# A change to a kernel

A Trainium2 kernel in Tile for eight cores. Each change is traced through the code before it is run; then its result is given, and at the end why.

## The inputs

From the reference program:

~~~python
D_MODEL = 2048
BATCH = 1
SEQ = 256
DEPTH = 1
GRID_W = 64
CTX_LEN = 256
EPS = 1e-6
MLA_HEADS = 8
MLA_NOPE = 128
MLA_ROPE = 64
MLA_V = 128
MLA_Q_RANK = 512
MLA_KV_RANK = 512
MLA_SCALE = (MLA_NOPE + MLA_ROPE) ** -0.5
ROPE_BASE = 10000.0
NA_HEADS = 4
NA_HEAD_DIM = 128
NA_KH = 8
NA_KW = 16
NA_SCALE = NA_HEAD_DIM ** -0.5
FN_GROUPS = 4
FN_CH = 128
MLA_WIDTH = MLA_HEADS * MLA_V
NA_WIDTH = NA_HEADS * NA_HEAD_DIM
FN_WIDTH = FN_GROUPS * FN_CH
MIX_WIDTH = MLA_WIDTH + NA_WIDTH + FN_WIDTH
IN_SPLITS = (MLA_Q_RANK, MLA_KV_RANK, MLA_ROPE, NA_WIDTH, NA_WIDTH, NA_WIDTH, FN_WIDTH)
IN_COLS = sum(IN_SPLITS)
D_FF = 5632
CONV_W = 3
Q_BLOCK = 128
kernel_name = 'hybrid_mla_natten_fnet_convffn_prefix'
_drawn_inputs = setup_float32
def setup_float32(seed: int = 0) -> dict:
    key = jax.random.key(0)
    ks = jax.random.split(key, 24)
    D = D_MODEL
    def nrm(k, shape, scale):
        return jax.random.normal(k, shape, jnp.float32) * scale
    return {
        'x': nrm(ks[0], (BATCH, SEQ, D), 1.0),
        'c': nrm(ks[1], (BATCH, D), 1.0),
        'ctx': nrm(ks[2], (BATCH, CTX_LEN, D), 1.0),
        'c_ctx': nrm(ks[3], (D,), 1.0),
        'w_mod': nrm(ks[4], (DEPTH, D, 6 * D), D ** -0.5),
        'b_mod': nrm(ks[5], (DEPTH, 6 * D), 0.02),
        'g_attn': 1.0 + nrm(ks[6], (DEPTH, D), 0.02),
        'g_ffn': 1.0 + nrm(ks[7], (DEPTH, D), 0.02),
        'w_in': nrm(ks[8], (DEPTH, D, IN_COLS), D ** -0.5),
        'g_q': 1.0 + nrm(ks[9], (DEPTH, MLA_Q_RANK), 0.02),
        'w_uq': nrm(ks[10], (DEPTH, MLA_Q_RANK, MLA_HEADS * (MLA_NOPE + MLA_ROPE)), MLA_Q_RANK ** -0.5),
        'g_kv': 1.0 + nrm(ks[11], (DEPTH, MLA_KV_RANK), 0.02),
        'w_ukv': nrm(ks[12], (DEPTH, MLA_KV_RANK, MLA_HEADS * (MLA_NOPE + MLA_V)), MLA_KV_RANK ** -0.5),
        'na_rpb': nrm(ks[13], (DEPTH, NA_HEADS, 2 * NA_KH - 1, 2 * NA_KW - 1), 0.1),
        'w_fnet': nrm(ks[14], (DEPTH, FN_GROUPS, FN_CH, FN_CH), FN_CH ** -0.5),
        'w_out': nrm(ks[15], (DEPTH, MIX_WIDTH, D), MIX_WIDTH ** -0.5),
        'w_up': nrm(ks[16], (DEPTH, D, 2 * D_FF), D ** -0.5),
        'conv_w': nrm(ks[17], (DEPTH, CONV_W, 2 * D_FF), CONV_W ** -0.5),
        'conv_b': nrm(ks[18], (DEPTH, 2 * D_FF), 0.02),
        'w_down': nrm(ks[19], (DEPTH, D_FF, D), D_FF ** -0.5),
        'g_final': 1.0 + nrm(ks[20], (D,), 0.02),
    }
def setup_float32(seed=0):
    import zlib
    import numpy as np
    out = dict(_drawn_inputs(seed))
    spreads = {}
    factors = {'g_attn': 8.0,
     'g_ffn': 3.832,
     'g_q': 8.0,
     'g_kv': 8.0,
     'na_rpb': 8.0,
     'conv_b': 4.87,
     'g_final': 2.891}
    for name, (base, spread) in spreads.items():
        noise = np.random.default_rng([zlib.crc32(name.encode()), seed]).standard_normal(out[name].shape)
        drawn = base * np.exp(spread * noise) if base else spread * noise
        out[name] = __import__('jax').numpy.asarray(drawn.astype(out[name].dtype))
    for name, factor in factors.items():
        out[name] = (out[name] * factor).astype(out[name].dtype)
    return out
def setup_inputs():
    return {k: jnp.asarray(v).astype(jnp.bfloat16) for k, v in setup_float32(0).items()}
~~~

## The kernel

This version passes the check below. Parts that the changes do not touch are left out, as marked.

~~~python
import math
import numpy as np
import ml_dtypes
import concourse.bass as bass
from concourse import mybir
from concourse.libnrt import PhysicalAddress, get_dma_mask_from_physical, logical_to_physical_core_id
BF = mybir.dt.bfloat16
F32 = mybir.dt.float32
HF = mybir.dt.float16
U16 = mybir.dt.uint16
ACT = mybir.ActivationFunctionType
OP = mybir.AluOpType
AX = mybir.AxisListType
EPS = 1e-6
MLA_SCALE = (128 + 64) ** -0.5
NA_SCALE = 128 ** -0.5
CORES = ("core_a", "core_b", "hbm")
GROUPS = [list(range(8))]
NEG = -1e30
def input_shard_spec():
    return {
        "x": (None, None, CORES),
        "ctx": (None, None, CORES),
        "w_out": (None, None, CORES),
        "w_down": (None, None, CORES),
        "w_uq": (None, None, CORES),
        "w_ukv": (None, None, CORES),
    }
def _constants():
# ... lines 30 to 36 left out
    J = np.zeros((128, 128))
# ... lines 38 to 43 left out
    C = (np.cos(a2) * s).reshape(2, 128, 2, 128)
    S = (-np.sin(a2) * s).reshape(2, 128, 2, 128)
# ... lines 46 to 60 left out
def kernel(tc, ins, outs):
# ... lines 62 to 68 left out
    V, A, T, G, SP = nc.vector, nc.scalar, nc.tensor, nc.gpsimd, nc.sync
    sync_dep = mybir.DependencyInfo(mybir.DependencyClass.Sync, mybir.DependencyReason.DATA)
    with tc.sbuf_pool(name="ov", bufs=1) as ov, tc.sbuf_pool(name="wt", bufs=1) as wp, tc.sbuf_pool(name="sb", bufs=1) as sb, \
            tc.psum_pool(name="ps", bufs=8) as pp, \
            tc.manual_schedule(engines={mybir.EngineType.PE, mybir.EngineType.DVE, mybir.EngineType.Activation, mybir.EngineType.SP, mybir.EngineType.Pool}):
        def psum(dt=F32):
            return pp.tile([128, 512 if dt == F32 else 1024], dt, tag="bank", name="bank")
        def st(shape, dt, name):
            return sb.tile(shape, dt, name=name)
        stream = []
        def wdma(out_ap, in_ap, after=None, ahead=1150000):
            d = SP.dma_start(out=out_ap, in_=in_ap)
            if after is not None:
                tc.add_manual_dep(d.ins, after.ins.name, sync_dep, reason="exchange first")
            run = in_ap.shape[-1] * 2
            size = 2 * math.prod(in_ap.shape) * (1 if run >= 512 else 2)
            total = 0
            for prev, n in reversed(stream):
                total += n
                if total >= ahead:
                    tc.add_manual_dep(d.ins, prev.ins.name, sync_dep, reason="stream depth")
                    break
            stream.append((d, size))
            return d
        dummy = st([128, 1], F32, "dummy")
        V.memset(dummy[:], 0.0)
        def preload(func, in_ap):
            A.activation(out=dummy[0:in_ap.shape[0], :], in_=in_ap, func=func, scale=0.0)
        pid = SP.partition_id()
        head = pid // 2
        half = pid % 2
        preload(ACT.Silu, dummy[:])
        xc = ov.tile([128, 4, 256], BF, name="xc", offset=72 * 1024)
        A.dma_start(out=xc[:, 0:2, :], in_=ins["x"][0].rearrange("(t p) c -> p t c", p=128))
        A.dma_start(out=xc[:, 2:4, :], in_=ins["ctx"][0].rearrange("(t p) c -> p t c", p=128))
        cc_raw = st([128, 2, 16], BF, "cc_raw")
        A.dma_start(out=cc_raw[:, 0, :], in_=ins["c"][0].rearrange("(p k) -> p k", p=128))
        A.dma_start(out=cc_raw[:, 1, :], in_=ins["c_ctx"].rearrange("(p k) -> p k", p=128))
        big = st([128, 576], BF, "big")
        G.dma_start(out=big[:], in_=t_big[:, :])
        og = ov.tile([128, 8, 256], HF, name="og", offset=0)
        nfg = ov.tile([128, 2, 8, 128], HF, name="nfg", offset=4 * 1024)
        cg = ov.tile([128, 8, 512], HF, name="cg", offset=8 * 1024)
        cst = st([128, 8, 4], F32, "cst")
        sst = st([128, 8, 4], F32, "sst")
        hT = ov.tile([128, 2, 8, 512], HF, name="hT", offset=16 * 1024 + 256)
        krT = st([64, 8, 64], HF, "krT")
        xg = st([128, 8, 520], U16, "xg")
        kvbA = ov.tile([128, 2, 512], HF, name="kvbA", offset=46 * 1024 + 256)
        kvbB = ov.tile([128, 2, 256], HF, name="kvbB", offset=48 * 1024 + 256)
        def open_block(bufs, n):
            cm = tc.collective(replica_groups=GROUPS, shared_outs=bufs, sems=n)
            return cm, cm.__enter__()
        def bcast(cc, i, dst, src, repeat):
            cc.remote_dma_broadcast_einops(dst, src, remote_sem=cc.sems[i], repeat=repeat)
            cc.wait_inc(cc.sems[i], 16, acquire=[dst])
        blk1, cc1 = open_block([og[:], nfg[:], cg[:], cst[:], sst[:], hT[:], krT[:], xg[:], kvbA[:], kvbB[:]], 12)
        prm = st([112, 128], BF, "prm")
        G.dma_start(out=prm[0:96, :], in_=ins["b_mod"][0].rearrange("(k p) -> k p", p=128))
        G.dma_start(out=prm[96:112, :], in_=ins["g_attn"][0].rearrange("(k p) -> k p", p=128))
        prm3 = st([96, 128], BF, "prm3")
        V.memset(prm3[:], 0.0)
        G.dma_start(out=prm3[0:4, :], in_=ins["g_q"][0].rearrange("(k p) -> k p", p=128))
        G.dma_start(out=prm3[4:8, :], in_=ins["g_kv"][0].rearrange("(k p) -> k p", p=128))
        G.dma_start(out=prm3[8:24, :], in_=ins["g_ffn"][0].rearrange("(k p) -> k p", p=128))
        G.dma_start(out=prm3[32:92, 0:31], in_=ins["na_rpb"][0].rearrange("h a b -> (h a) b"))
        ropek = st([64, 2, 64], F32, "ropek")
        ident, cosc, sinc = big[:, 0:128], big[:, 128:256], big[:, 256:384]
        maskc, J = big[:, 384:448], big[:, 448:576]
        vpid = V.partition_id()
        vhalf = vpid % 2
        tpid = T.partition_id()
        wm = ins["w_mod"][0].rearrange("(p k) (ch c) -> p k ch c", p=128, ch=6)
        wmod = {}
        for ch in (0, 1):
            wmod[ch] = ov.tile([128, 16, 256], BF, name=f"wmod{ch}", offset=(56 + 8 * ch) * 1024)
        for ch in (2, 4, 3, 5):
            wmod[ch] = wp.tile([128, 16, 256], BF, name=f"wmod{ch}", tag="wmodl", bufs=3)
        def ld_mod(ch, after=None):
            for kh in range(2):
                wdma(wmod[ch][:, kh * 8:kh * 8 + 8], wm[:, kh * 8:kh * 8 + 8, ch, bass.ds(pid * 256, 256)], after=after)
        ld_mod(1)
        ld_mod(0)
        wi = ins["w_in"][0].rearrange("(k p) c -> p k c", p=128)
        def w_in_tile(name, off, col, n=128):
            w = ov.tile([128, 16, n], BF, name=name, offset=off)
            def half_load(kh, after=None):
                wdma(w[:, kh * 8:kh * 8 + 8, :], wi[:, kh * 8:kh * 8 + 8, col], after=after)
            return w, half_load
        w_low, ld_low = w_in_tile("w_low", 32 * 1024 + 256, bass.ds(pid * 128, 128))
        w_a, ld_a = w_in_tile("w_a", 36 * 1024 + 256, bass.ds(head * 128 + half * 512 + 1600, 128))
        w_b, ld_b = w_in_tile("w_b", 42 * 1024 + 256, bass.ds(head * 128 + half * 1536 + 1088, 128))
        w_kr = ov.tile([128, 16, 64], BF, name="w_kr", offset=40 * 1024 + 256)
        ld_low(0)
        ld_low(1)
        SP.dma_start(out=ropek[:].rearrange("p a b -> p (a b)"), in_=t_own[bass.ds(pid * 64, 64), :])
        sqd = ov.tile([128, 4, 256], BF, name="sqd", offset=78 * 1024)
        ssp = st([128, 4], F32, "ssp")
        for tt in (0, 1):
            V.scalar_tensor_tensor(out=sqd[:, tt], in0=xc[:, tt], scalar=1.0, in1=xc[:, tt], op0=OP.mult, op1=OP.mult,
                                   accum_out=ssp[:, tt:tt + 1])
        for tt in (2, 3):
            A.activation(out=sqd[:, tt], in_=xc[:, tt], func=ACT.Square, accum_out=ssp[:, tt:tt + 1])
        cs = st([128, 16, 2], HF, "cs")
        A.activation(out=cs[:].rearrange("p k v -> p v k"), in_=cc_raw[:], func=ACT.Silu)
        preload(ACT.Sqrt, ssp[:, 2:3])
        identh = st([128, 128], HF, "identh")
        V.tensor_copy(identh[:], ident)
        identf = st([128, 128], F32, "identf")
        V.tensor_copy(identf[:], ident)
# ... lines 179 to 185 left out
        V.memset(epsb[:], EPS)
        def rsqrt_mean(dst, ss, n, shape, name):
            sq_ = st(shape, F32, name + "_sq")
            A.activation(out=sq_[:], in_=ss, func=ACT.Sqrt, bias=epsb[0:shape[0], :], scale=1.0 / n)
            V.reciprocal(out=dst, in_=sq_[:])
        bcast(cc1, 0, sst[:], ssp[:], "R p f -> S p R f")
        w_uq = wp.tile([128, 4, 192], BF, name="w_uq")
        w_ukv = wp.tile([128, 4, 256], BF, name="w_ukv")
        rope = st([128, 2, 2, 64], F32, "rope")
        def mod_cols(p, chs):
            for ch in chs:
                for t in range(2):
                    i = (ch * 2 + t) * 2
                    for k in range(16):
                        T.matmul(p[:, i:i + 2], lhsT=wmod[ch][:, k, t * 128:t * 128 + 128], rhs=cs[:, k, :],
                                 start=k == 0, stop=k == 15)
# ... lines 202 to 205 left out
        def mod0(kh):
            for t in range(2):
                for k in range(kh * 8, kh * 8 + 8):
                    T.matmul(pm0[t][:, 0:2], lhsT=wmod[0][:, k, t * 128:t * 128 + 128], rhs=cs[:, k, :], start=k == 0, stop=k == 15)
        ss0 = st([128, 4], F32, "ss0")
        V.tensor_reduce(out=ss0[:], in_=sst[:].rearrange("p s t -> p t s"), axis=AX.X, op=OP.add)
        rs0 = st([128, 4], F32, "rs0")
        rsqrt_mean(rs0[:], ss0[:], 2048, [128, 4], "rs0")
# ... lines 214 to 219 left out
        xn = ov.tile([128, 4, 256], HF, name="xn", offset=74 * 1024)
        for tt in range(4):
# ... lines 222 to 232 left out
        V.tensor_tensor(out=m1[:, 1], in0=pm1[:, 4:8].rearrange("p (t v) -> p t v", t=2),
                        in1=bown[:, 1, :].unsqueeze(2).to_broadcast([128, 2, 2]), op=OP.add)
        V.scalar_tensor_tensor(out=A1[:], in0=m1[:, 1], scalar=1.0, in1=gao[:].unsqueeze(2).to_broadcast([128, 2, 2]),
                               op0=OP.add, op1=OP.mult)
        mod0(1)
        pxr = psum(BF)
# ... lines 239 to 242 left out
        for t in range(2):
            V.tensor_scalar(out=m1[:, 0, t], in0=pm0[t][:, 0:2], scalar1=bown[:, 0, t:t + 1], scalar2=None, op0=OP.add)
        hown = ov.tile([128, 2, 512], HF, name="hown", offset=76 * 1024)
        for t in range(2):
            hi = V.tensor_scalar(out=hown[:, t, 0:256], in0=pxt[0][:, t * 256:t * 256 + 256], scalar1=A1[:, t, 0:1],
                                 scalar2=m1[:, 0, t, 0:1], op0=OP.mult, op1=OP.add)
            A.activation(out=hown[:, t, 256:512], in_=pxt[1][:, t * 256:t * 256 + 256], func=ACT.Identity,
                         scale=A1[:, t, 1:2], bias=m1[:, 0, t, 1:2])
            bcast(cc1, 1 + t, hT[:, t], hown[:, t], "R p f -> S p R f")
        A.copy(out=xsT[:].rearrange("p t c -> p (t c)"), in_=pxr[:, 0:512])
        def h_all(k):
            return hT[:, k % 2, k // 2, :]
        def h_x(k):
            return hT[:, k % 2, k // 2, 0:256]
        KS = list(range(0, 16, 2)) + list(range(1, 16, 2))
        def proj(out_, w, rhs):
            for k in KS:
                T.matmul(out_, lhsT=w[:, k, :], rhs=rhs(k), start=k == KS[0], stop=k == KS[-1])
        wdma(w_kr[:], wi[:, :, 1024:1088], after=hi)
        ld_a(0)
        ld_a(1)
# ... lines 264 to 266 left out
        rpbT = st([31, 5], BF, "rpbT")
        V.tensor_copy(rpbT[:], prmT3[0:31, bass.ds((vpid // 2) * 15 + 38 - vhalf * 2, 5)])
        gown = st([128, 1], F32, "gown")
        V.tensor_copy(gown[:], prmT3[:, bass.ds(vpid, 1)])
        gfo = st([128, 2], F32, "gfo")
        V.tensor_copy(gfo[:], prmT3[:, bass.ds(vpid * 2 + 8, 2)])
        pb = psum()
        pbv = pb[:, 0:320].rearrange("p (k i) -> p k i", i=5)
        def na_bias(lo, hi_):
            for kc in range(lo, hi_):
                T.matmul(pbv[0:64, kc, :], lhsT=J[0:31, 63 - kc:127 - kc], rhs=rpbT[:], start=True, stop=True)
        na_bias(0, 32)
        pw = psum()
        for _ in range(6):
            T.matmul(pw[:], lhsT=ident, rhs=big[:, 0:512], start=True, stop=True)
        pl = [psum(), psum()]
        for k in KS:
            for v in range(2):
                T.matmul(pl[v][:, 0:256], lhsT=w_low[:, k, :], rhs=h_all(k)[:, v * 256:v * 256 + 256], start=k == KS[0], stop=k == KS[-1])
        low = st([128, 512], HF, "low")
        lst = st([128, 4], F32, "lst")
        lowi = V.tensor_scalar(out=low[:, 0:256], in0=pl[0][:, 0:256], scalar1=gown[:], scalar2=None, op0=OP.mult)
        A.mul(out=low[:, 256:512], in_=pl[1][:, 0:256], mul=gown[:])
        lowsq = st([128, 512], HF, "lowsq")
# ... lines 291 to 293 left out
        def rope_nat(dst, pv, tab, t1, t2):
            V.tensor_tensor(out=t1, in0=pv, in1=tab[0], op=OP.mult)
            sv, rv, tv = [z.rearrange("p t (a b c) -> p t a b c", a=2, b=2) for z in (pv, tab[1], t2)]
            for b in range(2):
                V.tensor_tensor(out=tv[:, :, :, b, :], in0=sv[:, :, :, 1 - b, :], in1=rv[:, :, :, b, :], op=OP.mult)
            V.tensor_tensor(out=dst, in0=t1, in1=t2, op=OP.add)
        pkr = psum()
        for k in KS:
            T.matmul(pkr[0:64, 0:64], lhsT=hT[:, k % 2, k // 2, bass.ds(tpid * 64, 64)], rhs=w_kr[:, k, :],
                     start=k == KS[0], stop=k == KS[-1])
        na_bias(32, 64)
        nab = st([128, 4, 64], BF, "nab")
        pst = psum()
        for tt in range(4):
            T.matmul(pst[:, tt:tt + 1], lhsT=lowsq[:, tt * 128:tt * 128 + 128], rhs=onesh[:, 0:1], start=True, stop=True)
        V.tensor_copy(lst[:], pst[:, 0:4])
        bcast(cc1, 9, cst[:], lst[:], "R p f -> S p R f")
        krn = st([64, 64], HF, "krn")
        kt1 = st([64, 2, 64], F32, "kt1")
        rope_nat(krn[:].unsqueeze(1), pkr[0:64, 0:64].unsqueeze(1), (ropek[:, 0:1, :], ropek[:, 1:2, :]), kt1[:, 0:1, :], kt1[:, 1:2, :])
        for rl_ in range(2):
            V.tensor_tensor(out=nab[rl_ * 64:rl_ * 64 + 64], in0=pbv[0:64, :, 1 - rl_:5 - rl_].rearrange("p k i -> p i k"),
                            in1=maskc[0:64].unsqueeze(1).to_broadcast([64, 4, 64]), op=OP.add)
        w_fn = st([128, 128], BF, "w_fn")
        dft = st([128, 2, 2, 128], BF, "dft")
        wdma(w_ukv[:], ins["w_ukv"][0].rearrange("(k p) c -> p k c", p=128), after=lowi)
        wdma(w_uq[:], ins["w_uq"][0].rearrange("(k p) c -> p k c", p=128))
        wdma(rope[:].rearrange("p a b c -> p (a b c)"), t_rope[:, :])
        ld_b(0)
        ld_b(1)
        wdma(w_fn[:], ins["w_fnet"][0].rearrange("g c d -> (g c) d")[bass.ds(head * 128, 128), :])
        wdma(dft[:].rearrange("p a b c -> p (a b c)"), t_dft.rearrange("h p f -> (h p) f")[bass.ds(half * 128, 128), :])
        w_out = ov.tile([128, 16, 256], BF, name="w_out", offset=101 * 1024)
        wo = ins["w_out"][0].rearrange("(k p) c -> p k c", p=128)
        ld_mod(2)
        for kh in range(2):
            wdma(w_out[:, kh * 8:kh * 8 + 8], wo[:, kh * 8:kh * 8 + 8])
        ld_mod(4)
        ld_mod(3)
        prm2 = st([88, 64], BF, "prm2")
        for r0, src in ((0, ins["conv_w"][0]), (66, ins["conv_b"])):
            n = src.shape[0]
            for g in range(2):
                for v in range(n):
                    SP.dma_start(out=prm2[r0 + v * 22 + g * 11:r0 + v * 22 + g * 11 + 11, :],
                                 in_=src[v, bass.ds(pid * 704 + g * 5632, 704)].rearrange("(k p) -> k p", p=64))
        wu = ins["w_up"][0].rearrange("(k p) c -> p k c", p=128)
        w_up = ov.tile([128, 16, 1408], BF, name="w_up", offset=56 * 1024)
        def ld_up(gv, c0, cn, n, after=None):
            for kh in range(n):
                ks = slice(kh * 16 // n, (kh + 1) * 16 // n)
                wdma(w_up[:, ks, gv * 704 + c0:gv * 704 + c0 + cn],
                     wu[:, ks, bass.ds(pid * 704 + gv * 5632 + c0, cn)], after=after)
        ld_up(0, 0, 256, 2)
        def pair_send(i, buf):
            counts = set()
            for arm in tc.SwitchCoreId([mybir.EngineType.Pool]):
                r = arm.logical % 8
                to = logical_to_physical_core_id(arm.logical - r + (r ^ 1), arm.node_id_4, trn_type="TRN2")
                pa = PhysicalAddress.from_phys(to, node_id=arm.node_id_4)
                mask = get_dma_mask_from_physical(int(arm) % 128, to)
                counts.add(bin(mask).count("1"))
                ap = buf[:, r % 2, :]
                cc1.remote_dma(ap, ap, remote_sem=cc1.sems[i], pid=pa.pnc, routing_id=pa.rid, dma_engine_mask=mask)
            (n,) = counts
            cc1.wait_inc(cc1.sems[i], n, acquire=[buf[:]])
        pa = psum()
        for k in KS[:4]:
            T.matmul(pa[:], lhsT=w_a[:, k, :], rhs=h_all(k), start=k == KS[0], stop=False)
        p = psum(HF)
        T.transpose(p[0:64, 0:64], krn[:], identh[0:64, 0:64])
        krm = st([64, 64], HF, "krm")
        V.tensor_copy(krm[:], p[0:64, 0:64])
        bcast(cc1, 4, krT[:], krm[:], "R p f -> S p R f")
        for k in KS[4:]:
            T.matmul(pa[:], lhsT=w_a[:, k, :], rhs=h_all(k), start=False, stop=k == KS[-1])
        V.tensor_copy(kvbA[:, bass.ds(vhalf, 1), :], pa[:].unsqueeze(1))
        pair_send(10, kvbA)
        krTf = krT[:].rearrange("p r f -> p (r f)")
        na_kT, vT, fT = kvbA[:, 0, :], kvbA[:, 1, :], kvbB[:, 1, :]
        ssq = st([128, 6], F32, "ssq")
        V.tensor_reduce(out=ssq[:, 0:2], in_=cst[:, 0:4, 0:2].rearrange("p s t -> p t s"), axis=AX.X, op=OP.add)
        V.tensor_reduce(out=ssq[:, 2:6], in_=cst[:, 4:8, :].rearrange("p s t -> p t s"), axis=AX.X, op=OP.add)
        rqk = st([128, 6], F32, "rqk")
        rsqrt_mean(rqk[:], ssq[:], 512, [128, 6], "rqk")
        sq_sc = st([128, 2], F32, "sq_sc")
        V.tensor_scalar(out=sq_sc[:], in0=rqk[:, 0:2], scalar1=MLA_SCALE, scalar2=None, op0=OP.mult)
        def softmax_m(ps_in, scale_ap, scale_f, name):
            mx = st([128, 1], F32, name + "mx")
            V.tensor_reduce(out=mx[:], in_=ps_in, axis=AX.X, op=OP.max)
            nb = st([128, 1], F32, name + "nb")
            if scale_ap is not None:
                V.tensor_scalar(out=nb[:], in0=mx[:], scalar1=scale_ap, scalar2=-1.0, op0=OP.mult, op1=OP.mult)
            else:
                V.tensor_scalar(out=nb[:], in0=mx[:], scalar1=-scale_f, scalar2=None, op0=OP.mult)
            return nb
        def softmax_e(ps_in, scale_ap, scale_f, name, nb):
            e = sb.tile([128, 512], HF, name="sme", tag="sme", bufs=3)
            l = st([128, 1], F32, name + "l")
            A.activation(out=e[:], in_=ps_in, func=ACT.Exp, scale=scale_ap if scale_ap is not None else scale_f, bias=nb[:], accum_out=l[:])
            return e, l, name
        def softmax_a(*a):
            return softmax_e(*a, softmax_m(*a))
        def softmax_b(e, l, name):
            rl = st([128, 1], F32, name + "rl")
            V.reciprocal(out=rl[:], in_=l[:])
            pn = sb.tile([128, 512], HF, name="smp", tag="smp", bufs=2)
            V.tensor_scalar(out=pn[:], in0=e[:], scalar1=rl[:], scalar2=None, op0=OP.mult)
            return pn
        def p_transpose(pn, dstT, eng):
            ptp = psum(HF)
            for kt in range(4):
                T.transpose(ptp[:, kt * 128:kt * 128 + 128], pn[:, kt * 128:kt * 128 + 128], identh[:])
            src = ptp[:, 0:512].rearrange("p (k c) -> p k c", k=4)
            if eng is A:
                A.copy(out=dstT, in_=src)
            else:
                V.tensor_copy(dstT, src)
        kvn = st([128, 4, 256], HF, "kvn")
        for tp in range(2):
# ... lines 414 to 425 left out
        for tt in range(2):
# ... lines 427 to 430 left out
        for tt in range(4):
            T.transpose(ptk[:, tt * 128:tt * 128 + 128], kvn[:, tt, 0:128], identh[:])
        kT = st([128, 512], HF, "kT")
        A.copy(out=kT[:], in_=ptk[:, 0:512])
        preload(ACT.Exp, rqk[:, 0:1])
        qn = st([128, 2, 192], HF, "qn")
        V.tensor_copy(qn[:, :, 0:128], pv[:, :, 0:128])
        qt1 = st([128, 2, 64], F32, "qt1")
        qt2 = st([128, 2, 64], F32, "qt2")
        rope_nat(qn[:, :, 128:192], pv[:, :, 128:192], (rope[:, 0], rope[:, 1]), qt1[:], qt2[:])
        pqf = psum()
        for k in KS[:8]:
            T.matmul(pqf[:, 0:256], lhsT=w_b[:, k, :], rhs=h_x(k), start=k == KS[0], stop=False)
        ptq = psum(HF)
        for tt in range(2):
            T.transpose(ptq[:, tt * 128:tt * 128 + 128], qn[:, tt, 0:128], identh[:])
        for tt in range(2):
            T.transpose(ptq[0:64, 256 + tt * 128:256 + tt * 128 + 128], qn[:, tt, 128:192], identh[:])
        qT = st([128, 256], HF, "qT")
        qrT = st([64, 256], HF, "qrT")
        V.tensor_copy(qT[:], ptq[:, 0:256])
        V.tensor_copy(qrT[:], ptq[0:64, 256:512])
        pms = []
        for tt in range(2):
            p = psum()
            T.matmul(p[:], lhsT=qT[:, tt * 128:tt * 128 + 128], rhs=kT[:], start=True, stop=False)
            T.matmul(p[:], lhsT=qrT[:, tt * 128:tt * 128 + 128], rhs=krTf, start=False, stop=True)
            pms.append(p)
        for k in KS[8:]:
            T.matmul(pqf[:, 0:256], lhsT=w_b[:, k, :], rhs=h_x(k), start=False, stop=k == KS[-1])
        mla_s = [softmax_a(pms[tt][:], sq_sc[:, tt:tt + 1], None, f"mla{tt}") for tt in range(2)]
        V.tensor_copy(kvbB[:, bass.ds(vhalf, 1), :], pqf[:, 0:256].unsqueeze(1))
        pair_send(11, kvbB)
        ptv = psum(HF)
        for tt in range(4):
            T.transpose(ptv[:, tt * 128:tt * 128 + 128], vT[:, tt * 128:tt * 128 + 128], identh[:])
        p = psum()
        T.matmul(p[:, 0:128], lhsT=cosc, rhs=w_fn[:], start=True, stop=True)
        T.matmul(p[:, 128:256], lhsT=sinc, rhs=w_fn[:], start=True, stop=True)
        gfn = st([128, 256], HF, "gfn")
        A.copy(out=gfn[:], in_=p[:, 0:256])
        pT = st([128, 4, 256], HF, "pT")
        po = psum()
        omsg = st([128, 256], HF, "omsg")
        for tt in range(2):
            mp = softmax_b(*mla_s[tt])
            p_transpose(mp, pT[:, :, tt * 128:tt * 128 + 128], V)
            for kt in range(4):
                T.matmul(po[:, tt * 128:tt * 128 + 128], lhsT=kvn[:, kt, 128:256], rhs=pT[:, kt, tt * 128:tt * 128 + 128],
                         start=kt == 0, stop=kt == 3)
        A.copy(out=omsg[:], in_=po[:, 0:256])
        bcast(cc1, 6, og[:], omsg[:], "R p f -> S p R f")
        na_v = st([128, 4, 128], HF, "na_v")
        V.tensor_copy(na_v[:].rearrange("p a b -> p (a b)"), ptv[:, 0:512])
        na_qT = st([128, 128], HF, "na_qT")
        V.tensor_scalar(out=na_qT[:], in0=kvbB[:, 0, bass.ds(vhalf * 128, 128)], scalar1=NA_SCALE, scalar2=None, op0=OP.mult)
        pn = psum()
        T.matmul(pn[:, 0:256], lhsT=ident, rhs=nab[:].rearrange("p a k -> p (a k)"), start=True, stop=False)
        T.matmul(pn[:, 0:256], lhsT=na_qT[:], rhs=na_kT[:, 0:256], start=False, stop=True)
        T.matmul(pn[:, 256:512], lhsT=na_qT[:], rhs=na_kT[:, 256:512], start=True, stop=True)
        p = psum()
        for lb in range(2):
            T.matmul(p[:, lb * 256:lb * 256 + 256], lhsT=fT[:, lb * 128:lb * 128 + 128], rhs=gfn[:], start=True, stop=True)
        na_m = softmax_m(pn[:], None, 1.0, "na")
        na_s = softmax_e(pn[:], None, 1.0, "na", na_m)
        Hf = st([128, 2, 2, 128], HF, "Hf")
        A.copy(out=Hf[:].rearrange("p a b c -> p (a b c)"), in_=p[:])
        na_p = softmax_b(*na_s)
        pm2 = psum()
        mod_cols(pm2, (2,))
        npT = st([128, 4, 128], HF, "npT")
        p_transpose(na_p, npT[:], V)
        po2 = psum()
        for i, (lb, c) in enumerate([(0, 0), (1, 0), (0, 1), (1, 1)]):
            T.matmul(po2[:, 128:256], lhsT=Hf[:, lb, c, :], rhs=dft[:, c, lb, :], start=i == 0, stop=i == 3)
        for kt in range(4):
            T.matmul(po2[:, 0:128], lhsT=na_v[:, kt, :], rhs=npT[:, kt, :], start=kt == 0, stop=kt == 3)
        nfmsg = st([128, 2, 128], HF, "nfmsg")
        V.tensor_copy(nfmsg[:].rearrange("p a b -> p (a b)"), po2[:, 0:256])
        bcast(cc1, 5, nfg[:], nfmsg[:], "R p a f -> S p a R f")
        pm2v = pm2[:, 8:20].rearrange("p (a b) -> p a b", b=2)[:, :, 0]
        m2 = st([128, 6], F32, "m2")
        A2 = st([128, 2], F32, "A2")
        x1T = st([128, 2, 256], F32, "x1T")
        x1sq = st([128, 2, 256], HF, "x1sq")
        xmsg = st([128, 520], U16, "xmsg")
        xmb = xmsg[:, 0:516].bitcast(BF)
        px = [psum(), psum()]
        for kq in range(2):
            if kq == 1:
                mod_cols(pm2, (4, 3))
            for t in range(2):
                for kt in range(kq * 8, kq * 8 + 8):
                    if kt < 8:
                        rhs = og[:, kt, :]
                    else:
                        a, h = (kt - 8) // 4, (kt - 8) % 4
                        rhs = nfg[:, a, 2 * h:2 * h + 2, :]
                    T.matmul(px[t][:, 0:256], lhsT=w_out[:, kt, t * 128:t * 128 + 128], rhs=rhs, start=kt == 0, stop=kt == 15)
        V.tensor_tensor(out=m2[:, 0:2], in0=pm2v[:, 0:2], in1=bown[:, 2, :], op=OP.add)
        V.tensor_tensor(out=m2[:, 2:4], in0=pm2v[:, 2:4], in1=bown[:, 3, :], op=OP.add)
        V.tensor_tensor(out=m2[:, 4:6], in0=pm2v[:, 4:6], in1=bown[:, 4, :], op=OP.add)
        V.scalar_tensor_tensor(out=A2[:], in0=m2[:, 4:6], scalar=1.0, in1=gfo[:], op0=OP.add, op1=OP.mult)
        for t in range(2):
            V.tensor_copy(xmb[:, t * 258 + 256:t * 258 + 258], m2[:, 2 + t:3 + t].to_broadcast([128, 2]))
        ps1 = psum()
        for t in range(2):
            V.scalar_tensor_tensor(out=x1T[:, t, :], in0=px[t][:, 0:256], scalar=m2[:, t:t + 1], in1=xsT[:, t, :],
                                   op0=OP.mult, op1=OP.add)
            A.activation(out=x1sq[:, t, :], in_=x1T[:, t, :], func=ACT.Square)
            xi = V.tensor_scalar(out=xmb[:, t * 258:t * 258 + 256], in0=x1T[:, t, :], scalar1=A2[:, t:t + 1], scalar2=None, op0=OP.mult)
            if t == 0:
                bcast(cc1, 7, xg[:, :, 0:258], xmsg[:, 0:258], "R p f -> S p R f")
                ld_up(1, 0, 256, 2, after=xi)
        for tt in range(2):
            for t in range(2):
                T.matmul(ps1[:, tt:tt + 1], lhsT=x1sq[:, t, tt * 128:tt * 128 + 128], rhs=onesh[:, 0:1], start=t == 0, stop=t == 1)
        V.tensor_copy(xmsg[:, 516:520].bitcast(F32), ps1[:, 0:2])
        bcast(cc1, 8, xg[:, :, 258:520], xmsg[:, 258:520], "R p f -> S p R f")
        xgv = xg[:, :, 0:516].bitcast(BF).rearrange("p r (t c) -> p r t c", t=2)
        xgst = xg[:, :, 516:520].bitcast(F32)
        for gv in range(2):
            ld_up(gv, 256, 448, 4)
        wd = ins["w_down"][0].rearrange("(s q) c -> s q c", q=704)
        w_dn = ov.tile([128, 5, 8, 256], BF, name="w_dn", offset=24 * 1024)
        w_dh = ov.tile([64, 8, 256], BF, name="w_dh", offset=44 * 1024)
        for j in range(5):
            wdma(w_dn[:, j], wd[:, j * 128:j * 128 + 128, :].rearrange("s p c -> p s c"))
        wdma(w_dh[:], wd[:, 640:704, :].rearrange("s p c -> p s c"))
        wdma(wmod[5][:], wm[:, :, 5, bass.ds(pid * 256, 256)])
        gfr = st([1, 256], BF, "gfr")
        SP.dma_start(out=gfr[:], in_=ins["g_final"].rearrange("(a c) -> a c", a=1)[:, bass.ds(pid * 256, 256)])
        ss1 = st([128, 2], F32, "ss1")
        V.tensor_reduce(out=ss1[:], in_=xgst.rearrange("p s t -> p t s"), axis=AX.X, op=OP.add)
        rs1 = st([128, 2], F32, "rs1")
        rsqrt_mean(rs1[:], ss1[:], 2048, [128, 2], "rs1")
        preload(ACT.Silu, rs1[:, 0:1])
        dg = st([128, 2, 128], F32, "dg")
        for tt in range(2):
            V.tensor_scalar(out=dg[:, tt, :], in0=identf[:], scalar1=rs1[:, tt:tt + 1], scalar2=None, op0=OP.mult)
        blk1.__exit__(None, None, None)
        w_mix = ov.tile([128, 16, 128], BF, name="w_mix", offset=48 * 1024)
        actg = ov.tile([128, 5, 8, 256], BF, name="actg", offset=0 * 1024)
        acth = ov.tile([64, 8, 256], BF, name="acth", offset=20 * 1024)
        ygt = [ov.tile([128, 8, 258], U16, name=f"yg{tt}", offset=101 * 1024 + tt * 4128) for tt in range(2)]
        blk2, cc2 = open_block([actg[:], acth[:], ygt[0][:], ygt[1][:]], 8)
        rsb = st([128, 256], F32, "rsb")
        def up_mm(j):
            p = psum()
            for i in range(16):
                k = 2 * (i % 8) + i // 8
                if j < 5:
                    w = w_up[:, k, j * 128:j * 128 + 128]
                elif j < 10:
                    w = w_up[:, k, 704 + (j - 5) * 128:704 + (j - 4) * 128]
                else:
                    w = w_mix[:, k, :]
                T.matmul(p[:, 0:257], lhsT=w, rhs=xgv[:, k // 2, k % 2, 0:257], start=i == 0, stop=i == 15)
            return p
        def up_a(j, p):
            P = sb.tile([128, 258], F32, name="P", tag="P", bufs=3)
            V.tensor_tensor(out=P[:, 1:257], in0=p[:, 0:256], in1=rsb[:], op=OP.mult)
            V.tensor_scalar(out=P[:, 0:258:257], in0=p[:, 256:257].to_broadcast([128, 2]), scalar1=-1.0, scalar2=None, op0=OP.mult)
            bb = sb.tile([128, 1], F32, name="bb", tag="bb", bufs=3)
            V.scalar_tensor_tensor(out=bb[:], in0=p[:, 256:257], scalar=cws[:, j:j + 1], in1=cvp[:, 3, j:j + 1], op0=OP.mult, op1=OP.add)
            u = sb.tile([128, 256], F32, name="u", tag="u", bufs=6)
            A.activation(out=u[:], in_=P[:, 1:257], func=ACT.Identity, scale=cvp[:, 1, j:j + 1], bias=bb[:])
            return P, u
        def up_b(j, P, u):
            V.scalar_tensor_tensor(out=u[:], in0=P[:, 0:256], scalar=cvp[:, 0, j:j + 1], in1=u[:], op0=OP.mult, op1=OP.add)
            V.scalar_tensor_tensor(out=u[:], in0=P[:, 2:258], scalar=cvp[:, 2, j:j + 1], in1=u[:], op0=OP.mult, op1=OP.add)
            us[j] = u
            if j < 5 or j == 10:
                sg = ov.tile([128, 256], F32, name=f"sg{j}", offset=(52 + {4: 0, 10: 1}.get(j, j)) * 1024)
                n = 128 if j < 5 else 64
                A.activation(out=sg[0:n], in_=u[0:n], func=ACT.Silu)
                sgs[j] = sg
# ... lines 608 to 611 left out
        def gate(j, sg, vv, n):
            am = sb.tile([128, 256], BF, name="am", tag="am", bufs=3)
            V.tensor_tensor(out=am[0:n], in0=sg[0:n], in1=vv, op=OP.mult)
            dst = actg[:, j] if j < 5 else acth[:]
            bcast(cc2, j, dst, am[0:n], "R p f -> S p R f")
        x1n = st([128, 2, 256], F32, "x1n")
        order = [0, 1, 5, 6, 2, 3, 4, 7, 8, 9, 10]
        pend, mid, us, sgs = [], [], {}, {}
        def stage_a():
            jj, p = pend.pop(0)
            mid.append((jj, *up_a(jj, p)))
        for n, j in enumerate(order):
            pend.append((j, up_mm(j)))
            if n == 0:
                prb = psum()
                T.matmul(prb[:, 0:256], lhsT=onesf[:], rhs=dg[:].rearrange("p a b -> p (a b)"), start=True, stop=True)
                V.tensor_copy(rsb[:], prb[:, 0:256])
                p = psum(BF)
# ... lines 630 to 657 left out
        def down_mms(pd, tt, j):
            for s in range(8):
                if j < 5:
                    l, r = actg[:, j, s, tt * 128:tt * 128 + 128], w_dn[:, j, s, :]
                else:
                    l, r = acth[:, s, tt * 128:tt * 128 + 128], w_dh[:, s, :]
                T.matmul(pd[:, 0:256], lhsT=l, rhs=r, start=(j == 0 and s == 0), stop=(j == 5 and s == 7))
        yo = ov.tile([128, 2, 2048], BF, name="yo", offset=64 * 1024)
        def finish(pd, tt):
            x2 = ov.tile([128, 256], F32, name=f"x2{tt}", offset=72 * 1024 + tt * 1024)
            ymsg = ov.tile([128, 258], U16, name=f"ymsg{tt}", offset=74 * 1024 + tt * 1024)
            x2q = ov.tile([128, 256], BF, name=f"x2q{tt}", offset=81 * 1024 + tt * 512)
# ... lines 670 to 678 left out
        def store(yg, tt):
            ss2 = st([128, 1], F32, f"ss2{tt}")
            V.tensor_reduce(out=ss2[:], in_=yg[:, :, 256:258].bitcast(F32).rearrange("p s t -> p t s"), axis=AX.X, op=OP.add)
            rs2 = st([128, 1], F32, f"rs2{tt}")
            rsqrt_mean(rs2[:], ss2[:], 2048, [128, 1], f"rs2{tt}")
            yov = yo[:, tt].rearrange("p (r c) -> p r c", r=8)
            V.tensor_scalar(out=yov[:, 0:5], in0=yg[:, 0:5, 0:256].bitcast(BF), scalar1=rs2[:], scalar2=None, op0=OP.mult)
            A.mul(out=yov[:, 5:8], in_=yg[:, 5:8, 0:256].bitcast(BF), mul=rs2[:])
            SP.dma_start(out=out[0, tt * 128:tt * 128 + 128, :], in_=yo[:, tt])
# ... lines 688 to 691 left out
        for tt in range(2):
# ... lines 693 to 715 left out
~~~

## The check

Each version is built for the chip and then run in the instruction-level simulator with its race detector on. The run must end, and the outputs must be finite and agree with the reference within bounds. A version can fail by a data race, a semaphore race, a deadlock, NaN or inf, wrong values, a read of memory that it has not written, or a refusal by the build. The simulator fills memory that was never written with NaN and refuses most reads of bytes that still belong to an earlier tile. Tile gives a tile its slot at its first write; tiles of one tag take their slots in the order in which the code first writes them, while other ready work may be reordered; a deadlock over slots is found when the kernel is built.

## Change 1, to the kernel above

~~~diff
--- before.py
+++ after.py
@@ -138,6 +138,9 @@
         vpid = V.partition_id()
         vhalf = vpid % 2
         tpid = T.partition_id()
+        thalf = tpid % 2
+        apid = A.partition_id()
+        ahalf = apid % 2
         wm = ins["w_mod"][0].rearrange("(p k) (ch c) -> p k ch c", p=128, ch=6)
         wmod = {}
         for ch in (0, 1):
@@ -312,8 +315,9 @@
         kt1 = st([64, 2, 64], F32, "kt1")
         rope_nat(krn[:].unsqueeze(1), pkr[0:64, 0:64].unsqueeze(1), (ropek[:, 0:1, :], ropek[:, 1:2, :]), kt1[:, 0:1, :], kt1[:, 1:2, :])
         for rl_ in range(2):
-            V.tensor_tensor(out=nab[rl_ * 64:rl_ * 64 + 64], in0=pbv[0:64, :, 1 - rl_:5 - rl_].rearrange("p k i -> p i k"),
-                            in1=maskc[0:64].unsqueeze(1).to_broadcast([64, 4, 64]), op=OP.add)
+            V.scalar_tensor_tensor(out=nab[rl_ * 64:rl_ * 64 + 64], in0=pbv[0:64, :, 1 - rl_:5 - rl_].rearrange("p k i -> p i k"),
+                                   scalar=1.0 / NA_SCALE, in1=maskc[0:64].unsqueeze(1).to_broadcast([64, 4, 64]),
+                                   op0=OP.mult, op1=OP.add)
         w_fn = st([128, 128], BF, "w_fn")
         dft = st([128, 2, 2, 128], BF, "dft")
         wdma(w_ukv[:], ins["w_ukv"][0].rearrange("(k p) c -> p k c", p=128), after=lowi)
@@ -325,18 +329,8 @@
         wdma(dft[:].rearrange("p a b c -> p (a b c)"), t_dft.rearrange("h p f -> (h p) f")[bass.ds(half * 128, 128), :])
         w_out = ov.tile([128, 16, 256], BF, name="w_out", offset=101 * 1024)
         wo = ins["w_out"][0].rearrange("(k p) c -> p k c", p=128)
-        ld_mod(2)
         for kh in range(2):
             wdma(w_out[:, kh * 8:kh * 8 + 8], wo[:, kh * 8:kh * 8 + 8])
-        ld_mod(4)
-        ld_mod(3)
-        prm2 = st([88, 64], BF, "prm2")
-        for r0, src in ((0, ins["conv_w"][0]), (66, ins["conv_b"])):
-            n = src.shape[0]
-            for g in range(2):
-                for v in range(n):
-                    SP.dma_start(out=prm2[r0 + v * 22 + g * 11:r0 + v * 22 + g * 11 + 11, :],
-                                 in_=src[v, bass.ds(pid * 704 + g * 5632, 704)].rearrange("(k p) -> k p", p=64))
         wu = ins["w_up"][0].rearrange("(k p) c -> p k c", p=128)
         w_up = ov.tile([128, 16, 1408], BF, name="w_up", offset=56 * 1024)
         def ld_up(gv, c0, cn, n, after=None):
@@ -344,7 +338,6 @@
                 ks = slice(kh * 16 // n, (kh + 1) * 16 // n)
                 wdma(w_up[:, ks, gv * 704 + c0:gv * 704 + c0 + cn],
                      wu[:, ks, bass.ds(pid * 704 + gv * 5632 + c0, cn)], after=after)
-        ld_up(0, 0, 256, 2)
         def pair_send(i, buf):
             counts = set()
             for arm in tc.SwitchCoreId([mybir.EngineType.Pool]):
@@ -358,17 +351,16 @@
             (n,) = counts
             cc1.wait_inc(cc1.sems[i], n, acquire=[buf[:]])
         pa = psum()
-        for k in KS[:4]:
-            T.matmul(pa[:], lhsT=w_a[:, k, :], rhs=h_all(k), start=k == KS[0], stop=False)
+        def a_mm(lo, hi_):
+            for k in KS[lo:hi_]:
+                T.matmul(pa[:], lhsT=w_a[:, k, :], rhs=h_all(k), start=k == KS[0], stop=k == KS[-1])
+        a_mm(0, 4)
         p = psum(HF)
         T.transpose(p[0:64, 0:64], krn[:], identh[0:64, 0:64])
         krm = st([64, 64], HF, "krm")
         V.tensor_copy(krm[:], p[0:64, 0:64])
         bcast(cc1, 4, krT[:], krm[:], "R p f -> S p R f")
-        for k in KS[4:]:
-            T.matmul(pa[:], lhsT=w_a[:, k, :], rhs=h_all(k), start=False, stop=k == KS[-1])
-        V.tensor_copy(kvbA[:, bass.ds(vhalf, 1), :], pa[:].unsqueeze(1))
-        pair_send(10, kvbA)
+        a_mm(4, 8)
         krTf = krT[:].rearrange("p r f -> p (r f)")
         na_kT, vT, fT = kvbA[:, 0, :], kvbA[:, 1, :], kvbB[:, 1, :]
         ssq = st([128, 6], F32, "ssq")
@@ -438,9 +430,7 @@
         qt1 = st([128, 2, 64], F32, "qt1")
         qt2 = st([128, 2, 64], F32, "qt2")
         rope_nat(qn[:, :, 128:192], pv[:, :, 128:192], (rope[:, 0], rope[:, 1]), qt1[:], qt2[:])
-        pqf = psum()
-        for k in KS[:8]:
-            T.matmul(pqf[:, 0:256], lhsT=w_b[:, k, :], rhs=h_x(k), start=k == KS[0], stop=False)
+        a_mm(8, 12)
         ptq = psum(HF)
         for tt in range(2):
             T.transpose(ptq[:, tt * 128:tt * 128 + 128], qn[:, tt, 0:128], identh[:])
@@ -450,49 +440,54 @@
         qrT = st([64, 256], HF, "qrT")
         V.tensor_copy(qT[:], ptq[:, 0:256])
         V.tensor_copy(qrT[:], ptq[0:64, 256:512])
+        a_mm(12, 16)
+        ka = A.copy(out=kvbA[:, bass.ds(ahalf, 1), :], in_=pa[:].unsqueeze(1))
+        pair_send(10, kvbA)
         pms = []
         for tt in range(2):
             p = psum()
             T.matmul(p[:], lhsT=qT[:, tt * 128:tt * 128 + 128], rhs=kT[:], start=True, stop=False)
             T.matmul(p[:], lhsT=qrT[:, tt * 128:tt * 128 + 128], rhs=krTf, start=False, stop=True)
             pms.append(p)
-        for k in KS[8:]:
-            T.matmul(pqf[:, 0:256], lhsT=w_b[:, k, :], rhs=h_x(k), start=False, stop=k == KS[-1])
+        pqf = psum()
+        for k in KS:
+            T.matmul(pqf[:, 0:256], lhsT=w_b[:, k, :], rhs=h_x(k), start=k == KS[0], stop=k == KS[-1])
         mla_s = [softmax_a(pms[tt][:], sq_sc[:, tt:tt + 1], None, f"mla{tt}") for tt in range(2)]
-        V.tensor_copy(kvbB[:, bass.ds(vhalf, 1), :], pqf[:, 0:256].unsqueeze(1))
+        kb = A.copy(out=kvbB[:, bass.ds(ahalf, 1), :], in_=pqf[:, 0:256].unsqueeze(1))
         pair_send(11, kvbB)
-        ptv = psum(HF)
-        for tt in range(4):
-            T.transpose(ptv[:, tt * 128:tt * 128 + 128], vT[:, tt * 128:tt * 128 + 128], identh[:])
-        p = psum()
-        T.matmul(p[:, 0:128], lhsT=cosc, rhs=w_fn[:], start=True, stop=True)
-        T.matmul(p[:, 128:256], lhsT=sinc, rhs=w_fn[:], start=True, stop=True)
-        gfn = st([128, 256], HF, "gfn")
-        A.copy(out=gfn[:], in_=p[:, 0:256])
         pT = st([128, 4, 256], HF, "pT")
         po = psum()
         omsg = st([128, 256], HF, "omsg")
         for tt in range(2):
             mp = softmax_b(*mla_s[tt])
             p_transpose(mp, pT[:, :, tt * 128:tt * 128 + 128], V)
+            if tt == 0:
+                ptv = psum(HF)
+                for t4 in range(4):
+                    T.transpose(ptv[:, t4 * 128:t4 * 128 + 128], vT[:, t4 * 128:t4 * 128 + 128], identh[:])
+            else:
+                p = psum()
+                T.matmul(p[:, 0:128], lhsT=cosc, rhs=w_fn[:], start=True, stop=True)
+                T.matmul(p[:, 128:256], lhsT=sinc, rhs=w_fn[:], start=True, stop=True)
+                gfn = st([128, 256], HF, "gfn")
+                A.copy(out=gfn[:], in_=p[:, 0:256])
             for kt in range(4):
                 T.matmul(po[:, tt * 128:tt * 128 + 128], lhsT=kvn[:, kt, 128:256], rhs=pT[:, kt, tt * 128:tt * 128 + 128],
                          start=kt == 0, stop=kt == 3)
-        A.copy(out=omsg[:], in_=po[:, 0:256])
+        oi = A.copy(out=omsg[:], in_=po[:, 0:256])
         bcast(cc1, 6, og[:], omsg[:], "R p f -> S p R f")
-        na_v = st([128, 4, 128], HF, "na_v")
-        V.tensor_copy(na_v[:].rearrange("p a b -> p (a b)"), ptv[:, 0:512])
-        na_qT = st([128, 128], HF, "na_qT")
-        V.tensor_scalar(out=na_qT[:], in0=kvbB[:, 0, bass.ds(vhalf * 128, 128)], scalar1=NA_SCALE, scalar2=None, op0=OP.mult)
         pn = psum()
+        na_qT = kvbB[:, 0, bass.ds(thalf * 128, 128)]
         T.matmul(pn[:, 0:256], lhsT=ident, rhs=nab[:].rearrange("p a k -> p (a k)"), start=True, stop=False)
-        T.matmul(pn[:, 0:256], lhsT=na_qT[:], rhs=na_kT[:, 0:256], start=False, stop=True)
-        T.matmul(pn[:, 256:512], lhsT=na_qT[:], rhs=na_kT[:, 256:512], start=True, stop=True)
+        T.matmul(pn[:, 0:256], lhsT=na_qT, rhs=na_kT[:, 0:256], start=False, stop=True)
+        T.matmul(pn[:, 256:512], lhsT=na_qT, rhs=na_kT[:, 256:512], start=True, stop=True)
         p = psum()
         for lb in range(2):
             T.matmul(p[:, lb * 256:lb * 256 + 256], lhsT=fT[:, lb * 128:lb * 128 + 128], rhs=gfn[:], start=True, stop=True)
-        na_m = softmax_m(pn[:], None, 1.0, "na")
-        na_s = softmax_e(pn[:], None, 1.0, "na", na_m)
+        na_m = softmax_m(pn[:], None, NA_SCALE, "na")
+        na_s = softmax_e(pn[:], None, NA_SCALE, "na", na_m)
+        na_v = st([128, 4, 128], HF, "na_v")
+        V.tensor_copy(na_v[:].rearrange("p a b -> p (a b)"), ptv[:, 0:512])
         Hf = st([128, 2, 2, 128], HF, "Hf")
         A.copy(out=Hf[:].rearrange("p a b c -> p (a b c)"), in_=p[:])
         na_p = softmax_b(*na_s)
@@ -506,8 +501,19 @@
         for kt in range(4):
             T.matmul(po2[:, 0:128], lhsT=na_v[:, kt, :], rhs=npT[:, kt, :], start=kt == 0, stop=kt == 3)
         nfmsg = st([128, 2, 128], HF, "nfmsg")
-        V.tensor_copy(nfmsg[:].rearrange("p a b -> p (a b)"), po2[:, 0:256])
+        ni = V.tensor_copy(nfmsg[:].rearrange("p a b -> p (a b)"), po2[:, 0:256])
         bcast(cc1, 5, nfg[:], nfmsg[:], "R p a f -> S p a R f")
+        ld_mod(2)
+        ld_mod(4)
+        ld_mod(3, after=oi)
+        prm2 = st([88, 64], BF, "prm2")
+        for r0, src in ((0, ins["conv_w"][0]), (66, ins["conv_b"])):
+            n = src.shape[0]
+            for g in range(2):
+                for v in range(n):
+                    SP.dma_start(out=prm2[r0 + v * 22 + g * 11:r0 + v * 22 + g * 11 + 11, :],
+                                 in_=src[v, bass.ds(pid * 704 + g * 5632, 704)].rearrange("(k p) -> k p", p=64))
+        ld_up(0, 0, 256, 2)
         pm2v = pm2[:, 8:20].rearrange("p (a b) -> p a b", b=2)[:, :, 0]
         m2 = st([128, 6], F32, "m2")
         A2 = st([128, 2], F32, "A2")
@@ -541,7 +547,6 @@
             xi = V.tensor_scalar(out=xmb[:, t * 258:t * 258 + 256], in0=x1T[:, t, :], scalar1=A2[:, t:t + 1], scalar2=None, op0=OP.mult)
             if t == 0:
                 bcast(cc1, 7, xg[:, :, 0:258], xmsg[:, 0:258], "R p f -> S p R f")
-                ld_up(1, 0, 256, 2, after=xi)
         for tt in range(2):
             for t in range(2):
                 T.matmul(ps1[:, tt:tt + 1], lhsT=x1sq[:, t, tt * 128:tt * 128 + 128], rhs=onesh[:, 0:1], start=t == 0, stop=t == 1)
@@ -549,6 +554,7 @@
         bcast(cc1, 8, xg[:, :, 258:520], xmsg[:, 258:520], "R p f -> S p R f")
         xgv = xg[:, :, 0:516].bitcast(BF).rearrange("p r (t c) -> p r t c", t=2)
         xgst = xg[:, :, 516:520].bitcast(F32)
+        ld_up(1, 0, 256, 2, after=xi)
         for gv in range(2):
             ld_up(gv, 256, 448, 4)
         wd = ins["w_down"][0].rearrange("(s q) c -> s q c", q=704)
~~~

### Trace

1. Hunks in order.
 - (a) New names `thalf`, `apid`, `ahalf`: registers on the T and A engines.
 - (b) `nab` becomes `scalar_tensor_tensor`, `pbv * (1/NA_SCALE) + maskc`. It touches bank `pb` and tile `nab`.
 - (c) `ld_mod(2)`, `ld_mod(4)`, `ld_mod(3)`, the `prm2` loads and `ld_up(0, 0, 256, 2)` leave their place around `w_out`. Touched: tag `wmodl` (bufs=3), `prm2`, `w_up`.
 - (d) `a_mm` splits the 16 steps into `pa` as 4+4+4+4. The copy to `kvbA` and `pair_send(10, ...)` move after `qrT`.
 - (e) The early `pqf` steps go, and the whole `pqf` chain sits after `pms`. The copies into `kvbA` and `kvbB` move to A.
 - (f) `ptv` and `gfn` move into the `tt` loop, `na_v` moves down, and `na_qT` becomes a slice of `kvbB` without scale. The neighbourhood softmax takes `NA_SCALE`.
 - (g) `ni` and `oi` are named. The loads of (c) reappear after `bcast(cc1, 5, ...)`, with `ld_mod(3, after=oi)`.
 - (h) `ld_up(1, 0, 256, 2, after=xi)` moves after `bcast(cc1, 8, ...)`.

2. (a) `ahalf = apid % 2` is used in `kvbA[:, bass.ds(ahalf, 1), :]`, issued on A. `thalf` is used in a T operand. Each register belongs to the engine that reads it, and all have the same form as `vhalf`.

3. (b) Is the algebra kept? Before: bias + mask + (q·NA_SCALE)·k, softmax scale 1. After: (bias/NA_SCALE + mask) + q·k, then `softmax_m` gives nb = -NA_SCALE·max and Exp uses scale NA_SCALE. The bias term returns to bias. For a mask entry of about -1e30 (`NEG`; its use is in the left-out `_constants`), scaling by 0.088 still gives exp = 0. In columns 256 to 511 q·k is scaled once, as before. Operands are one PSUM tensor and one SBUF tensor, both starting at partition 0; the Trainium skill's PSUM page allows a VectorE instruction one PSUM tensor input. Values agree.

4. (d) Does `a_mm` give one group? Trip 0, k = KS[0] = 0: start True, stop False. Trip 4, k = 8: False, False. Trip 15, k = 15: start False, stop True. The calls (0,4), (4,8), (8,12), (12,16) cover each step once. Could another group clear `pa`'s bits in between? Each `psum()` takes its own bank, and `pa` is live until `ka` reads it, so `ptq`, `ptk` and the others land elsewhere. The chain is intact.

5. (d) Does a reader of `kvbA` now come before its send? Readers are `vT` in the `ptv` transposes (first `tt` trip) and `na_kT` in `pn`. Both follow `pair_send(10, kvbA)` with its `wait_inc(..., acquire=[buf[:]])`. `fT` and `na_qT` read `kvbB` after `pair_send(11, kvbB)`. The names `na_kT, vT, fT` are only views made earlier. Closed by those two acquires.

6. (e) Can A or PE block in a circle? PE: qT transposes, `a_mm(12, 16)`, `pms`, `pqf`, then `ptp` for tt = 0, `ptv`, `po`. A: `ka`, two Exp, `kb`, `gfn` copy, omsg. `ka` needs `pa`; Exp needs `pms` and V's max; `kb` needs `pqf`. V does both maxima, then `softmax_b` and the copies. Each wait points to earlier work. `gfn` is written in trip tt = 1, before `Hf`'s matmuls read it.

7. (f) Banks from here: `pms` twice, `pqf`, `ptp`, `ptv`, `po`, then `ptp`, `p`, `pn`, `p`. `pms` banks are free after the Exps and `pqf` after `kb`. `ptv` is held until `na_v`, which follows `na_m` on V. `na_m` needs `pn`, which takes about the tenth slot, with `pms`, `pqf` and a `ptp` already releasable without `ptv`. No circle appears. Live when the last `p` is first written are at most `ptv`, `po`, `pn`, `p`, under 8.

8. (c), (g) Who writes `wmod[2]` before its first read? The creation line is `wmod[ch] = wp.tile([128, 16, 256], BF, ..., tag="wmodl", bufs=3)`, which writes nothing. The only writer is `ld_mod(2)`, through `wdma(wmod[ch][:, kh * 8:kh * 8 + 8], ...)`. Is the reader after it? The reader of ch = 2 is the pair

 `pm2 = psum()`
 `mod_cols(pm2, (2,))`

 which sits after `na_p = softmax_b(*na_s)` and before `npT`. Neither the hunk ending at `na_p` nor the hunk beginning at `for kt in range(4):` contains it. The first covers old lines 450 to 498 and the second starts at 506. The seven lines between are `pm2`, `mod_cols`, `npT`, `p_transpose`, `po2`, the `for i` line and its matmul, so they stay. `ld_mod(2)` now comes after `bcast(cc1, 5, nfg[:], ...)`, later in code order.

9. Running it: in `mod_cols`, ch = 2, t = 0, i = 8, k = 0 is `T.matmul(pm2[:, 8:10], lhsT=wmod[2][:, 0, 0:128], rhs=cs[:, 0, :], start=True)`. At that point no instruction has written any byte of `wmod[2]`, and tag `wmodl` has had no first write at all (2, 4, 3, 5 are all later). The last trip, t = 1, k = 15, reads `wmod[2][:, 15, 128:256]`, equally unwritten. Could reordering rescue it? Dependencies follow code order, so the later DMA is a write after this read, not its source; moreover PE is listed in `tc.manual_schedule`. The tile holds no slot when it is read.

10. Might a left-out line load it? The removed `ld_mod(2)` was the load that served this read, and the diff moves that load rather than adding a second. No printed line before `mod_cols(pm2, (2,))` writes the tile. The left-out lines are not guessed at further.

11. ch 4 and 3: `mod_cols(pm2, (4, 3))` runs in `kq == 1`, after their loads. `after=oi` names an A copy already issued, so it can be met. `prm2` now loads before the FFN stage; its reading lines lie in a left-out part, so their place is unseen. `w_up` loads precede `up_mm`.

12. (h) `xi` in the moved `ld_up(1, ...)` is the t = 1 instruction rather than t = 0. It depends on nothing that this load feeds, so only time is lost.

13. Weighing: the arithmetic, banks, exchanges and queues hold. One fault is certain on every schedule: `mod_cols(pm2, (2,))` reads `wmod[2]` ahead of its only load. The expected form is a read of a tile that nothing has written, seen by the builder for a tile without a slot or by the simulator as unwritten memory. NaN downstream, or a build complaint, would be another face of the same read. The forecast is G.

Verdict before the run: it reads memory that it has not written, or goes out of bounds (chance of passing: 3 in 100).

### Result

The version read memory that it had not written, or went out of bounds.

~~~text
concourse.bass_interp.WorkerFailure: Worker process crashed during simulation: 1 (exit code 1), 2 (exit code 1), 7 (exit code 1)
Worker 1 raised RuntimeError: Attempt to read data for sbuf tensor wmod2_152 (id: 25) accessed memory that's uninitialized
(The other workers' errors are in this exception's `raised`, and on stderr.)
~~~

## Trying a fix

Step 8 found this fault: worker 1's message names wmod2_152, the tile that `mod_cols(pm2, (2,))` reads before `ld_mod(2)`, its only load. Moving those products to the chunk 4 and 3 group keeps every load after the exchange, as the change wants.

~~~diff
--- before.py
+++ after.py
@@ -493,5 +493,4 @@
         na_p = softmax_b(*na_s)
         pm2 = psum()
-        mod_cols(pm2, (2,))
         npT = st([128, 4, 128], HF, "npT")
         p_transpose(na_p, npT[:], V)
@@ -525,5 +524,5 @@
         for kq in range(2):
             if kq == 1:
-                mod_cols(pm2, (4, 3))
+                mod_cols(pm2, (2, 4, 3))
             for t in range(2):
                 for kt in range(kq * 8, kq * 8 + 8):
~~~

All three `wmodl` tiles are now loaded before their products, and `m2` reads `pm2` only after them. Chunk 5 reuses a slot after those reads. `pm2` takes its bank later, beside the two `px` banks, so the count of 8 holds. Chunk columns in `pm2` stay disjoint and each group is finished before the next. The risk left is a fault the stopped run hid, such as a left-out early reader of `prm2`. Chance of passing: 88 in 100.

The patched version passed the check.

The run confirms that the read now follows its load and that nothing hidden shows in the check; the patched version was not run on a chip. The patch cures the fault and gives up the chunk 2 products' place under the softmax. Placing `ld_mod(2)` right after `pair_send(11, kvbB)` would also put the load ahead of the read in code; that was not run. "All three `wmodl` tiles" is false: `for ch in (2, 4, 3, 5)` makes four. "Every load" holds for the moved loads only, and in code order; `w_out` loads earlier.

## Why change 1 failed

A tile's load must precede its reader in code: that comes from the code and the message. Before the change, the early load beside the `w_out` loads protected this read. A chip would be harmed as well (not run): stale SBUF bytes would enter `pm2v[:, 0:2]`, then `m2[:, 0:2]`, which multiplies `px[t]` in `x1T`.

The trace in hindsight. Steps 8 and 9 decided it, and they hold.

Step 7 is loose in "`pn`, which takes about the tenth slot". By first writes from `pms`, the order is two `pms`, `pqf`, `ptp`, `ptv`, `po`, `ptp`, `p`, `pn`, so `pn` is ninth. The conclusion stands.

The result settles the doubt in step 13 between a build complaint and a simulator stop: the failing version built, so the missing slot that step 9 names did not stop the build, and the simulator refused the read. It also bears out step 10, which rested on left-out lines holding no other load of the tile. Step 11 left the place of the `prm2` readers open; the patched version keeps those loads late and passed, so no reader stands ahead of them.

To carry over. When a change moves a load later in a kernel, find every reader of that tile, including those in unchanged lines between the hunks, and check that the load still precedes the first one in code order.
